# A change to a kernel

A Trainium2 kernel in Tile for eight cores. Each change is traced through the code before it is run; then its result is given, and at the end why.

## The inputs

From the reference program:

~~~python
D_MODEL = 1024
BATCH = 1
SEQ = 256
DEPTH = 2
N_A_LAYERS = DEPTH // 2
N_B_LAYERS = DEPTH - N_A_LAYERS
A_CHUNK = 128
A_GROUPS = 8
A_WIDTH = 2 * D_MODEL
A_GROUP_DIM = A_WIDTH // A_GROUPS
B_HEADS = 16
B_HEAD_DIM = D_MODEL // B_HEADS
B_BLOCK = 256
B_TOPK = 3
B_QCHUNK = 32
N_EXPERTS = 64
TOP_K = 8
N_GROUPS = 8
TOPK_GROUPS = 4
EXPERT_DIM = 256
SHARED_DIM = 256
ROUTED_SCALE = 2.5
MOE_ROW_BLOCK = 128
RMS_EPS = 1e-6
LN_EPS = 1e-5
NEG_INF = -1e30
kernel_name = 'hybrid_gmlp_moba_moe_yoco'
_drawn_inputs = setup_float32
def setup_float32(seed: int = 0) -> dict:
    key = jax.random.key(0)
    ks = jax.random.split(key, 32)
    f32 = jnp.float32
    def nrm(k, shape, s):
        return jax.random.normal(k, shape, f32) * s
    D = D_MODEL
    return {
        'x': nrm(ks[0], (BATCH, SEQ, D), 1.0),
        'c': nrm(ks[1], (BATCH, D), 1.0),
        'ada_w': nrm(ks[2], (DEPTH, D, 6 * D), 0.2 * D ** -0.5),
        'ada_b': nrm(ks[3], (DEPTH, 6 * D), 0.02),
        'norm_mix': 1.0 + nrm(ks[4], (DEPTH, D), 0.02),
        'norm_ffn': 1.0 + nrm(ks[5], (DEPTH, D), 0.02),
        'a_w_in': nrm(ks[6], (N_A_LAYERS, D, 2 * A_WIDTH), D ** -0.5),
        'a_b_in': nrm(ks[7], (N_A_LAYERS, 2 * A_WIDTH), 0.02),
        'a_ln_g': 1.0 + nrm(ks[8], (N_A_LAYERS, A_WIDTH), 0.02),
        'a_ln_b': nrm(ks[9], (N_A_LAYERS, A_WIDTH), 0.02),
        'a_w_s': nrm(ks[10], (N_A_LAYERS, A_GROUPS, A_CHUNK, A_CHUNK), 0.5 * A_CHUNK ** -0.5),
        'a_b_s': 1.0 + nrm(ks[11], (N_A_LAYERS, A_GROUPS, A_CHUNK), 0.02),
        'a_w_out': nrm(ks[12], (N_A_LAYERS, A_WIDTH, D), A_WIDTH ** -0.5),
        'kv_norm': 1.0 + nrm(ks[13], (D,), 0.02),
        'kv_ada_w': nrm(ks[14], (D, 2 * D), 0.2 * D ** -0.5),
        'kv_ada_b': nrm(ks[15], (2 * D,), 0.02),
        'kv_w_k': nrm(ks[16], (D, D), D ** -0.5),
        'kv_w_v': nrm(ks[17], (D, D), D ** -0.5),
        'b_w_q': nrm(ks[18], (N_B_LAYERS, D, D), D ** -0.5),
        'b_w_o': nrm(ks[19], (N_B_LAYERS, D, D), D ** -0.5),
        'moe_router': nrm(ks[20], (DEPTH, D, N_EXPERTS), D ** -0.5),
        'moe_bias': nrm(ks[21], (DEPTH, N_EXPERTS), 0.01),
        'moe_w_gate': nrm(ks[22], (DEPTH, N_EXPERTS, D, EXPERT_DIM), D ** -0.5),
        'moe_w_up': nrm(ks[23], (DEPTH, N_EXPERTS, D, EXPERT_DIM), D ** -0.5),
        'moe_w_down': nrm(ks[24], (DEPTH, N_EXPERTS, EXPERT_DIM, D), EXPERT_DIM ** -0.5),
        'sh_w_gate': nrm(ks[25], (DEPTH, D, SHARED_DIM), D ** -0.5),
        'sh_w_up': nrm(ks[26], (DEPTH, D, SHARED_DIM), D ** -0.5),
        'sh_w_down': nrm(ks[27], (DEPTH, SHARED_DIM, D), SHARED_DIM ** -0.5),
        'final_norm': 1.0 + nrm(ks[28], (D,), 0.02),
    }
def setup_float32(seed=0):
    import zlib
    import numpy as np
    out = dict(_drawn_inputs(seed))
    spreads = {}
    factors = {'norm_mix': 8.0,
     'norm_ffn': 3.374,
     'a_b_in': 8.0,
     'a_ln_g': 8.0,
     'a_ln_b': 8.0,
     'a_b_s': 8.0,
     'kv_norm': 8.0,
     'kv_ada_w': 3.145,
     'kv_ada_b': 8.0,
     'final_norm': 2.739}
    for name, (base, spread) in spreads.items():
        noise = np.random.default_rng([zlib.crc32(name.encode()), seed]).standard_normal(out[name].shape)
        drawn = base * np.exp(spread * noise) if base else spread * noise
        out[name] = __import__('jax').numpy.asarray(drawn.astype(out[name].dtype))
    for name, factor in factors.items():
        out[name] = (out[name] * factor).astype(out[name].dtype)
    return out
def setup_inputs():
    return {k: jnp.asarray(v).astype(jnp.bfloat16) for k, v in setup_float32(0).items()}
~~~

## The kernel

This version passes the check below. Lines that stand in the diff are not repeated here, as marked.

~~~python
from contextlib import ExitStack
from concourse import mybir, bass
BF = mybir.dt.bfloat16
F16 = mybir.dt.float16
F32 = mybir.dt.float32
AF = mybir.ActivationFunctionType
ALU = mybir.AluOpType
# ... lines 8 to 14 stand in the diff
        "ada_w": (None, W, None),
        "kv_ada_w": (W, None),
        "a_ln_g": (None, W),
        "a_ln_b": (None, W),
        "a_w_s": (None, W, None, None),
        "a_b_s": (None, W, None),
        "a_w_out": (None, W, None),
        "kv_w_k": (None, W),
        "kv_w_v": (None, W),
        "b_w_q": (None, None, W),
        "b_w_o": (None, W, None),
        "moe_w_gate": (None, W, None, None),
        "moe_w_up": (None, W, None, None),
        "moe_w_down": (None, W, None, None),
        "sh_w_gate": (None, None, W),
        "sh_w_up": (None, None, W),
        "sh_w_down": (None, W, None),
    }
def kernel(tc, ins, outs):
    nc = tc.nc
    es = ExitStack()
    with es:
        cst = es.enter_context(tc.tile_pool(name="cst", bufs=1))
        exp = es.enter_context(tc.tile_pool(name="exp", bufs=NEXP))
        wk = es.enter_context(tc.tile_pool(name="wk", bufs=2))
        ps = es.enter_context(tc.tile_pool(name="ps", bufs=4, space=bass.MemoryType.PSUM))
        pacc = es.enter_context(tc.tile_pool(name="pacc", bufs=1, space=bass.MemoryType.PSUM))
        def T(shape, dt, name):
            return cst.tile(shape, dt, name=name)
        adaA_d = T([128, 8, 16], F32, "adaA_d")
# ... lines 45 to 59 stand in the diff
            inc = cc.remote_dma_broadcast_einops(dst[:], src, remote_sem=s, repeat="R p f -> S p R f")
            cc.wait_inc(s, inc, acquire=[dst[:]])
        def agk(dst, src):
            s = next(semi)
            inc = cc.remote_dma_broadcast_einops(dst[:].rearrange("p k (r t) -> p k r t", r=8), src, remote_sem=s, repeat="R p k f -> S p k R f")
            cc.wait_inc(s, inc, acquire=[dst[:]])
        def a2a(dst, src):
            s = next(semi)
            inc = cc.remote_dma_broadcast_einops(dst[:], src, remote_sem=s, rearrange="R p S f -> S p R f")
            cc.wait_inc(s, inc, acquire=[dst[:]])
        chain = []
# ... lines 71 to 136 stand in the diff
            u = t[:, 2048:4096].rearrange("p (k f) -> p k f", k=8)
            d = t[:, 4096:6144].rearrange("p (f n) -> p f n", f=2)
            bulk(g, ins["moe_w_gate"][l, e].rearrange("(k p) f -> p k f", p=128))
            bulk(u, ins["moe_w_up"][l, e].rearrange("(k p) f -> p k f", p=128))
            bulk(d, ins["moe_w_down"][l, e].rearrange("(f p) n -> p f n", p=128))
            return g, u, d
        ident = T([128, 128], F16, "ident")
        identb = T([128, 128], BF, "identb")
        onesb = T([128, 128], BF, "onesb")
        one_row = T([1, 128], BF, "one_row")
        epsc = T([128, 1], F32, "epsc")
        cmask = T([128, 128], BF, "cmask")
        sel = T([8, 8, 128], F16, "sel")
        nc.gpsimd.memset(ident[:], 0.0)
        nc.gpsimd.affine_select(out=ident[:], in_=ident[:], compare_op=ALU.not_equal, fill=1.0, base=0, pattern=[[-1, 128]], channel_multiplier=1)
        nc.vector.memset(onesb[:], 1.0)
        nc.vector.memset(one_row[:], 1.0)
        nc.vector.memset(epsc[:], 1e-6)
        mhalf = T([128, 1], F32, "mhalf")
        nc.vector.memset(mhalf[:], -0.5)
        nc.vector.tensor_copy(out=identb[:], in_=ident[:])
        nc.gpsimd.memset(cmask[:], 0.0)
        nc.gpsimd.affine_select(out=cmask[:], in_=cmask[:], compare_op=ALU.is_ge, fill=-1e30, base=0, pattern=[[-1, 128]], channel_multiplier=1)
        nc.gpsimd.memset(sel[:], 0.0)
        nc.gpsimd.affine_select(out=sel[:], in_=sel[:], compare_op=ALU.not_equal, fill=1.0, base=0, pattern=[[-1, 8], [0, 128]], channel_multiplier=1)
        def bank(name):
            return ps.tile([128, 512], F32, name=name, tag="bk")
        def bankh(name, dt=F16):
            return ps.tile([128, 1024], dt, name=name, tag="bk")
        p = bank("p_c")
        nc.tensor.matmul(out=p[:, 0:1], lhsT=crow[:], rhs=one_row[:, 0:1], start=True, stop=True)
        cth = T([128, 1], F32, "cth")
        ccol = T([128, 1], F32, "ccol")
        csil = T([128, 1], F16, "csil")
        nc.vector.tensor_copy(out=ccol[:], in_=p[:, 0:1])
        nc.scalar.activation(out=cth[:], in_=ccol[:], func=AF.Tanh, scale=0.5)
        nc.vector.tensor_scalar(out=cth[:], in0=cth[:], scalar1=0.5, scalar2=0.5, op0=ALU.mult, op1=ALU.add)
        nc.vector.tensor_mul(out=csil[:], in0=cth[:], in1=ccol[:])
        def ada_part(dst_sb, wtile, c0, n, o0=0):
# ... lines 176 to 185 stand in the diff
        vc = T([128, 166], F32, "vc")
        nc.vector.tensor_copy(out=vc[:], in_=p[:, 0:166])
        V2 = 128
        mod = T([128, 112], F32, "mod")
        def ada_sum(dst, c0, n, bias0):
            t = wk.tile([128, 64], F32, name=f"as{c0}", tag="adas")
            nc.vector.tensor_reduce(out=t[:, 0:n], in_=dst[:].rearrange("p r c -> p c r"), axis=AX.X, op=ALU.add)
            if isinstance(bias0, int):
                nc.vector.tensor_add(out=mod[:, c0 : c0 + n], in0=t[:, 0:n], in1=vc[:, bias0 : bias0 + n])
            else:
                for a, b0, m in bias0:
                    nc.vector.tensor_add(out=mod[:, c0 + a : c0 + a + m], in0=t[:, a : a + m], in1=vc[:, b0 : b0 + m])
# ... lines 198 to 209 stand in the diff
        h0 = early[0][:, 4096:6144].bitcast(F16).rearrange("p (t d) -> p t d", t=8)
        for half in range(2):
            p = bankh(f"p_x{half}")
            pv = p[:].rearrange("p (k t) -> p k t", k=4)
            for kk in range(4):
                k = half * 4 + kk
                for t in range(2):
                    nc.tensor.transpose(out=pv[:, kk, t * 128 : (t + 1) * 128], in_=xn[:, t, k * 128 : (k + 1) * 128], identity=ident[:])
            for kk in range(4):
                k = half * 4 + kk
                if kk % 2 == 0:
                    nc.vector.tensor_scalar(out=h0[:, k, :], in0=pv[:, kk, :], scalar1=Amix[:, k : k + 1], scalar2=mod[:, k : k + 1], op0=ALU.mult, op1=ALU.add)
                else:
                    nc.scalar.activation(out=h0[:, k, :], in_=pv[:, kk, :], func=AF.Identity, scale=Amix[:, k : k + 1], bias=mod[:, k : k + 1])
        xT = T([128, 8, 32], F32, "xT")
        p = bankh("p_xo", BF)
        for k in range(8):
            nc.tensor.transpose(out=p[:, k * 32 : (k + 1) * 32], in_=xo[:, k * 128 : (k + 1) * 128], identity=identb[0:32, 0:32])
        nc.vector.tensor_copy(out=xT[:].rearrange("p k t -> p (k t)"), in_=p[:, 0:256])
        wT = T([128, 128], BF, "wT")
        p = bankh("p_ws", BF)
        nc.tensor.transpose(out=p[:, 0:128], in_=wsr[:], identity=identb[:])
        nc.vector.tensor_copy(out=wT[:], in_=p[:, 0:128])
        nc.gpsimd.affine_select(out=wT[:], in_=wT[:], compare_op=ALU.is_ge, fill=0.0, base=0, pattern=[[1, 128]], channel_multiplier=-1)
        Cb = T([128, 2, 128], F32, "Cb")
        p = bank("p_cb")
        for d in range(2):
            nc.tensor.matmul(out=p[:, d * 128 : (d + 1) * 128], lhsT=Lb[:, d * 128 : (d + 1) * 128], rhs=wT[:], start=True, stop=False)
            nc.tensor.matmul(out=p[:, d * 128 : (d + 1) * 128], lhsT=one_row[:], rhs=bsrow[:], start=False, stop=True)
        nc.vector.tensor_copy(out=Cb[:].rearrange("p a b -> p (a b)"), in_=p[:, 0:256])
        v = T([128, 2, 256], F32, "v")
        bst = T([128, 2, 6], F32, "bst")
        for t in range(2):
            p = bank(f"p_gv{t}")
            for k in range(8):
# ... lines 245 to 252 stand in the diff
            for k in range(8):
                nc.tensor.matmul(out=p[:, 0:256], lhsT=winu[:, k, d * 128 : (d + 1) * 128], rhs=h0[:, k, :], start=(k == 0), stop=(k == 7))
            nc.scalar.activation(out=u[:, d, :], in_=p[:, 0:256], func=AF.Gelu_apprx_tanh, bias=vc[:, V2 + 36 + d : V2 + 37 + d])
        vn = T([128, 2, 256], F16, "vn")
        mv = T([128, 2, 2], F32, "mv")
        rs2 = T([128, 2], F32, "rs2")
        for t in range(2):
            bnc = wk.tile([128, 8, 6], F32, name=f"bnc{t}", tag="bnc")
            nc.vector.tensor_copy(out=bnc[:], in_=bn_d[:, :, t * 6 : (t + 1) * 6])
            nc.vector.bn_aggr(out=mv[:, t, :], in_=bnc[:])
            nc.vector.tensor_scalar(out=rs2[:, t : t + 1], in0=mv[:, t, 1:2], scalar1=1e-5, scalar2=None, op0=ALU.add)
            nc.gpsimd.tensor_tensor(out=rs2[:, t : t + 1], in0=rs2[:, t : t + 1], in1=mhalf[:], op=ALU.pow)
            nc.vector.tensor_scalar(out=vn[:, t, :], in0=v[:, t, :], scalar1=mv[:, t, 0:1], scalar2=rs2[:, t : t + 1], op0=ALU.subtract, op1=ALU.mult)
        y = T([128, 2, 256], F16, "y")
        for d in range(2):
            p = bank(f"p_sv{d}")
            for t in range(2):
                nc.tensor.matmul(out=p[:, t * 128 : (t + 1) * 128], lhsT=vn[:, t, d * 128 : (d + 1) * 128], rhs=wT[:], start=True, stop=True)
            tmp = wk.tile([128, 2, 128], F32, name=f"svt{d}", tag="svt")
            nc.vector.scalar_tensor_tensor(
                out=tmp[:], in0=p[:, 0:256].rearrange("p (a b) -> p a b", a=2), scalar=vc[:, V2 + 32 + d : V2 + 33 + d],
                in1=Cb[:, d : d + 1, :].broadcast_to([128, 2, 128]), op0=ALU.mult, op1=ALU.add)
            nc.vector.tensor_mul(out=y[:, d, :], in0=tmp[:].rearrange("p a b -> p (a b)"), in1=u[:, d, :])
        adaB_s = T([128, 32], F32, "adaB_s")
        ada_part(adaB_s, adw, 16, 32)
        ag(adaB_d, adaB_s[:])
# ... lines 279 to 294 stand in the diff
            for r in range(8):
                nc.tensor.matmul(out=p[:, 0:256], lhsT=ident[:], rhs=dst[:, r, :], start=(r == 0), stop=(r == 7))
            x2 = T([128, 8, 32], F32, f"xT{i}")
            nc.vector.tensor_add(out=x2[:].rearrange("p k t -> p (k t)"), in0=p[:, 0:256], in1=xT_cur[0][:].rearrange("p k t -> p (k t)"))
            xT_cur[0] = x2
        xT_cur = [xT]
        pacc_t = pacc.tile([128, 2048], F32, name="acc_g", tag="acc")
        for D in range(8):
            for d in range(2):
                nc.tensor.matmul(out=pacc_t[:, D * 256 : (D + 1) * 256], lhsT=wout[:, d, D * 128 : (D + 1) * 128], rhs=y[:, d, :], start=(d == 0 and D % 2 == 0), stop=(d == 1), skip_group_check=True)
        evac_gate(lambda D: pacc_t[:, D * 256 : (D + 1) * 256], 16, po[0])
        exchange(rs_d[0], 0, po[0])
        def rms_bc(i):
            x = xT_cur[0]
            sq = wk.tile([128, 8, 32], BF, name=f"sq{i}", tag="sq")
            nc.vector.tensor_mul(out=sq[:], in0=x[:], in1=x[:])
            p = bank(f"p_ss{i}")
            for k in range(8):
                nc.tensor.matmul(out=p[:, 0:32], lhsT=onesb[:], rhs=sq[:, k, :], start=(k == 0), stop=(k == 7))
            rs = wk.tile([128, 32], F32, name=f"rs{i}", tag="rsr")
            nc.scalar.activation(out=rs[:], in_=p[:, 0:32], func=AF.Ln, scale=1.0 / 1024, bias=epsc[:])
            nc.scalar.activation(out=rs[:], in_=rs[:], func=AF.Exp, scale=-0.5)
# ... lines 317 to 393 stand in the diff
                for k in range(8):
                    nc.tensor.matmul(out=p[0:32, j * 256 : (j + 1) * 256], lhsT=w[:, k, :], rhs=hv[:, k], start=(k == 0), stop=(k == 7))
            sga = T([32, 256], F16, f"sga{l}")
            sact = T([32, 256], F16, f"sact{l}")
            nc.scalar.activation(out=sga[:], in_=p[0:32, 0:256], func=AF.Silu)
            nc.vector.tensor_mul(out=sact[:], in0=sga[:], in1=p[0:32, 256:512])
            acc = pacc.tile([128, 2048], F32, name=f"acc{l}", tag="acc")
            for D in range(8):
                nc.tensor.matmul(out=acc[:, D * 256 : (D + 1) * 256], lhsT=shd[l][:, D * 128 : (D + 1) * 128], rhs=sact[:], start=(D % 2 == 0), stop=False, skip_group_check=True)
            for e in range(8):
                g, uu, d = wts[e]
                pg = bank(f"p_g{l}{e}")
                pu = bank(f"p_u{l}{e}")
                for w, pp in ((g, pg), (uu, pu)):
                    for f in range(2):
                        for k in range(8):
                            nc.tensor.matmul(out=pp[:, f * 256 : (f + 1) * 256], lhsT=w[:, k, f * 128 : (f + 1) * 128], rhs=hv[:, k], start=(k == 0), stop=(k == 7))
                sg = wk.tile([128, 2, 256], F16, name=f"sg{l}{e}", tag="sg")
                a1 = wk.tile([128, 2, 256], F16, name=f"a1{l}{e}", tag="a1")
                nc.scalar.activation(out=sg[:].rearrange("p a b -> p (a b)"), in_=pg[:], func=AF.Silu)
                nc.gpsimd.tensor_mul(out=sg[:], in0=sg[:], in1=Wb[:, e : e + 1, :].broadcast_to([128, 2, 256]))
                nc.vector.tensor_mul(out=a1[:].rearrange("p a b -> p (a b)"), in0=sg[:].rearrange("p a b -> p (a b)"), in1=pu[:])
                for D in range(8):
                    for f in range(2):
# ... lines 418 to 439 stand in the diff
        ag(adaC_d, adaC_s[:])
        ada_sum(adaC_d, 48, 64, [(0, 48, 48), (48, V2, 16)])
        nc.vector.scalar_tensor_tensor(out=Affn[1][:], in0=mod[:, 80:88], scalar=1.0, in1=vc[:, 120:128], op0=ALU.add, op1=ALU.mult)
        Aq = T([128, 8], F32, "Aq")
        Akv = T([128, 8], F32, "Akv")
        nc.vector.scalar_tensor_tensor(out=Aq[:], in0=mod[:, 56:64], scalar=1.0, in1=vc[:, 104:112], op0=ALU.add, op1=ALU.mult)
        nc.vector.scalar_tensor_tensor(out=Akv[:], in0=mod[:, 104:112], scalar=1.0, in1=vc[:, V2 + 16 : V2 + 24], op0=ALU.add, op1=ALU.mult)
        B16 = T([128, 16], F16, "B16")
        nc.vector.tensor_copy(out=B16[:, 0:8], in_=mod[:, 48:56])
        nc.vector.tensor_copy(out=B16[:, 8:16], in_=mod[:, 96:104])
        wf = {}
        p = bank("p_qb")
        qb = T([128, 3], F32, "qb")
        for j, (nm, A, b0) in enumerate((("q", Aq, 0), ("k", Akv, 8), ("v", Akv, 8))):
            f = T([128, 8, 128], F16, f"wf{nm}")
            nc.gpsimd.tensor_mul(out=f[:], in0=qkvo[nm][:], in1=A[:].unsqueeze(2).broadcast_to([128, 8, 128]))
            wf[nm] = f
            for k in range(8):
                nc.tensor.matmul(out=p[:, j : j + 1], lhsT=qkvo[nm][:, k, :], rhs=B16[:, b0 + k : b0 + k + 1], start=(k == 0), stop=(k == 7))
        nc.vector.tensor_copy(out=qb[:], in_=p[:, 0:3])
        xnn = norm_mod(2, None, None)
        agk(ag_d[1], xnn[:])
        xv = ag_d[1][:]
        qk = {}
        for j, nm in enumerate(("q", "k")):
            p = bank(f"p_{nm}")
            for k in range(8):
                nc.tensor.matmul(out=p[:, 0:256], lhsT=wf[nm][:, k, :], rhs=xv[:, k], start=(k == 0), stop=(k == 7))
            t = T([128, 256], F16, f"{nm}T")
            nc.vector.tensor_scalar(out=t[:], in0=p[:, 0:256], scalar1=qb[:, j : j + 1], scalar2=None, op0=ALU.add)
            qk[nm] = t
        vt = T([128, 2, 128], F16, "vt")
        p = bank("p_vt")
        for t in range(2):
            for k in range(8):
                nc.tensor.matmul(out=p[:, t * 128 : (t + 1) * 128], lhsT=xv[:, k, 128 * t : 128 * t + 128], rhs=wf["v"][:, k, :], start=(k == 0), stop=(k == 7))
        nc.vector.tensor_copy(out=vt[:].rearrange("p a b -> p (a b)"), in_=p[:, 0:256])
        po_o = bank("p_oT")
        nmx = T([128, 4], F32, "nmx")
        psum_ = T([128, 4], F32, "psums")
        for hh in range(2):
            for qt in range(2):
                n = 128 * (qt + 1)
                c = hh * 2 + qt
                sl = slice(hh * 64, hh * 64 + 64)
                p = bank(f"p_s{c}")
                nc.tensor.matmul(out=p[:, 0:n], lhsT=qk["q"][sl, qt * 128 : (qt + 1) * 128], rhs=qk["k"][sl, 0:n], start=True, stop=False, skip_group_check=True)
                nc.tensor.matmul(out=p[:, n - 128 : n], lhsT=identb[:], rhs=cmask[:], start=False, stop=True, skip_group_check=True)
                nc.vector.tensor_reduce(out=nmx[:, c : c + 1], in_=p[:, 0:n], axis=AX.X, op=ALU.max)
                nc.vector.tensor_scalar(out=nmx[:, c : c + 1], in0=nmx[:, c : c + 1], scalar1=-0.125, scalar2=None, op0=ALU.mult)
                P = wk.tile([128, 256], F16, name=f"P{c}", tag="P", bufs=4)
                nc.scalar.activation(out=P[:, 0:n], in_=p[:, 0:n], func=AF.Exp, scale=0.125, bias=nmx[:, c : c + 1], accum_out=psum_[:, c : c + 1])
                nc.vector.reciprocal(out=psum_[:, c : c + 1], in_=psum_[:, c : c + 1])
                nc.vector.tensor_scalar(out=P[:, 0:n], in0=P[:, 0:n], scalar1=psum_[:, c : c + 1], scalar2=None, op0=ALU.mult)
                pt = bankh(f"p_pt{c}")
                for j in range(qt + 1):
                    nc.tensor.transpose(out=pt[:, j * 128 : (j + 1) * 128], in_=P[:, j * 128 : (j + 1) * 128], identity=ident[:])
                PT = wk.tile([128, 256], F16, name=f"PT{c}", tag="PT", bufs=4)
                nc.vector.tensor_copy(out=PT[:, 0:n], in_=pt[:, 0:n])
                for j in range(qt + 1):
                    nc.tensor.matmul(out=po_o[sl, qt * 128 : (qt + 1) * 128], lhsT=vt[:, j, sl], rhs=PT[:, j * 128 : (j + 1) * 128], start=(j == 0), stop=(j == qt), skip_group_check=True)
        oT = T([128, 256], F16, "oT")
        nc.vector.tensor_scalar(out=oT[:], in0=po_o[:, 0:256], scalar1=qb[:, 2:3], scalar2=None, op0=ALU.add)
        acc = pacc.tile([128, 2048], F32, name="acc_o", tag="acc")
        for D in range(8):
# ... lines 505 to 511 stand in the diff
            nc.tensor.transpose(out=p[0:32, k * 128 : (k + 1) * 128], in_=o[:, k, :], identity=ident[:])
        ob = T([32, 1024], BF, "ob")
        nc.vector.tensor_copy(out=ob[:], in_=p[0:32, :])
        ag(fin_d, ob[:])
        nc.sync.dma_start(out=outs[0][0].rearrange("(r p) d -> p r d", p=32), in_=fin_d)
~~~

## The check

Each version is built for the chip and then run in the instruction-level simulator with its race detector on. The run must end, and the outputs must be finite and agree with the reference within bounds. A version can fail by a data race, a semaphore race, a deadlock, NaN or inf, wrong values, a read of memory that it has not written, or a refusal by the build. The simulator fills memory that was never written with NaN and refuses most reads of bytes that still belong to an earlier tile. Tile gives a tile its slot at its first write; tiles of one tag take their slots in the order in which the code first writes them, while other ready work may be reordered; a deadlock over slots is found when the kernel is built. The race detector takes semaphore waits and drains, with what follows from them, as order. Queue order serves between TensorE's matmuls and transposes, except in the row-tile case below; on another engine it does not order a compute instruction's write after an earlier compute instruction's read, whatever the distance. It also counts as data races, when nothing orders them, two engines on one PSUM bank and 32-partition quadrant, reads included; two matmuls from different row tiles of one tiling mode into one bank and quadrant; and two Pool instructions in which different Q7 cores both read or both write the same 16 partitions, the cores being counted from each operand's start partition. A wait on an engine's compute instruction covers its earlier compute instructions. Most reads of SBUF or PSUM bytes last written under another tensor's name are refused, padding included.

## Change 1, to the kernel above

~~~diff
--- before.py
+++ after.py
@@ -8,7 +8,7 @@
 AX = mybir.AxisListType
 W = ("core_a", "core_b", "hbm")
 G = [list(range(8))]
-NEXP = 6
+NEXP = 9
 def input_shard_spec():
     return {
         "c": (None, W),
@@ -45,15 +45,15 @@
         adaB_d = T([128, 8, 32], F32, "adaB_d")
         adaC_d = T([128, 8, 64], F32, "adaC_d")
         bn_d = T([128, 8, 12], F32, "bn_d")
+        wt_d = [T([8, 8, 32], F16, f"wt_d{l}") for l in range(2)]
         XB = T([128, 4, 2048], F16, "XB")
-        XC = T([128, 3, 2048], F16, "XC")
         def xv_(t, i):
             return t[:, i, :].rearrange("p (a b) -> p a b", a=8)
-        ag_d = [xv_(XB, 0), xv_(XB, 1), xv_(XC, 0)]
-        rs_d = [xv_(XB, 2), xv_(XB, 3), xv_(XC, 1), xv_(XC, 2)]
+        ag_d = [xv_(XB, 0), xv_(XB, 1), xv_(XB, 0)]
+        rs_d = [xv_(XB, 2), xv_(XB, 3), xv_(XB, 2), xv_(XB, 3)]
         fin_d = XB[0:32].rearrange("p a b -> p (a b)").bitcast(BF).rearrange("p (r d) -> p r d", r=8)
-        shared = [adaA_d, adaB_d, adaC_d, bn_d, XB, XC]
-        cc = es.enter_context(tc.collective(replica_groups=G, shared_outs=[t[:] for t in shared], sems=12))
+        shared = [adaA_d, adaB_d, adaC_d, bn_d, *wt_d, XB]
+        cc = es.enter_context(tc.collective(replica_groups=G, shared_outs=[t[:] for t in shared], sems=14))
         semi = iter(cc.sems)
         def ag(dst, src):
             s = next(semi)
@@ -71,66 +71,65 @@
         def load(out, in_, q=None):
             i = (q or nc.sync).dma_start(out=out, in_=in_)
             return i
+        SYNC = mybir.DependencyInfo(mybir.DependencyClass.Sync, mybir.DependencyReason.DATA)
+        NOSYNC = mybir.DependencyInfo(mybir.DependencyClass.NoSync, mybir.DependencyReason.DATA)
+        gates = []
+        def gate(inst):
+            gates.append(inst)
         def bulk(out, in_):
             i = nc.sync.dma_start(out=out, in_=in_)
-            if len(chain) >= 3:
-                tc.add_manual_dep(i.ins, chain[-3].ins.name, mybir.DependencyInfo(mybir.DependencyClass.Sync, mybir.DependencyReason.DATA), reason="pace")
+            for g in gates:
+                tc.add_manual_dep(i.ins, g.ins.name, SYNC, reason="pace")
+            gates.clear()
+            if chain:
+                tc.add_manual_dep(i.ins, chain[-1].ins.name, NOSYNC, reason="order")
             chain.append(i)
             return i
         crow = T([1, 128], BF, "crow")
-        load(crow[:], ins["c"][:, :])
+        bulk(crow[:], ins["c"][:, :])
         early = [exp.tile([128, 6144], BF, name=f"early{i}", tag="ex") for i in range(2)]
+        adw = exp.tile([128, 6144], BF, name="adw0", tag="ex")
+        adw_src = ins["ada_w"][0]
+        bulk(adw[:, 0:2048], adw_src[:, 0:2048])
         xt = early[0][:, 0:2048].rearrange("p (t d) -> p t d", t=2)
         bulk(xt, ins["x"][0].rearrange("(t p) d -> p t d", p=128))
         vec1 = T([128, 128], BF, "vec1")
         load(vec1[0:96, :], ins["ada_b"].rearrange("l (r c) -> (l r) c", c=128), nc.scalar)
         load(vec1[96:112, :], ins["norm_mix"].rearrange("l (r c) -> (l r) c", c=128), nc.scalar)
         load(vec1[112:128, :], ins["norm_ffn"].rearrange("l (r c) -> (l r) c", c=128), nc.scalar)
-        adw = exp.tile([128, 6144], BF, name="adw0", tag="ex")
-        adw_src = ins["ada_w"][0]
-        bulk(adw[:, 0:2048], adw_src[:, 0:2048])
         pid_sp = nc.sync.partition_id()
         w_in = ins["a_w_in"][0].rearrange("(k p) n -> p k n", p=128)
         winu = early[1][:, 0:2048].rearrange("p (k n) -> p k n", k=8)
         winv = early[1][:, 2048:4096].rearrange("p (k n) -> p k n", k=8)
-        bulk(winv, w_in[:, :, bass.ds(pid_sp * 256 + 2048, 256)])
-        bulk(winu, w_in[:, :, bass.ds(pid_sp * 256, 256)])
+        wout = early[1][:, 4096:6144].rearrange("p (k n) -> p k n", k=2)
         vec2 = T([38, 128], BF, "vec2")
+        b_in = ins["a_b_in"][0].rearrange("(r c) -> r c", c=128)
+        bulk(vec2[36:38, :], b_in[bass.ds(pid_sp * 2, 2), :])
+        bvrow = T([1, 256], BF, "bvrow")
+        bulk(bvrow[:], ins["a_b_in"][:, bass.ds(pid_sp * 256 + 2048, 256)])
         load(vec2[0:16, :], ins["kv_ada_b"].rearrange("(r c) -> r c", c=128), nc.scalar)
         load(vec2[16:24, :], ins["kv_norm"].rearrange("(r c) -> r c", c=128), nc.scalar)
         load(vec2[24:32, :], ins["final_norm"].rearrange("(r c) -> r c", c=128), nc.scalar)
         load(vec2[32:34, :], ins["a_ln_g"][0].rearrange("(r c) -> r c", c=128), nc.scalar)
         load(vec2[34:36, :], ins["a_ln_b"][0].rearrange("(r c) -> r c", c=128), nc.scalar)
-        b_in = ins["a_b_in"][0].rearrange("(r c) -> r c", c=128)
-        load(vec2[36:38, :], b_in[bass.ds(pid_sp * 2, 2), :])
-        bvrow = T([1, 256], BF, "bvrow")
-        load(bvrow[:], ins["a_b_in"][:, bass.ds(pid_sp * 256 + 2048, 256)])
+        wsr = T([128, 128], BF, "wsr")
+        bsrow = T([1, 128], BF, "bsrow")
+        Lb = T([128, 256], BF, "Lb")
         xo = T([32, 1024], BF, "xo")
-        load(xo[:], ins["x"][0, bass.ds(pid_sp * 32, 32), :])
-        wsr = T([128, 128], BF, "wsr")
-        load(wsr[:], ins["a_w_s"][0, 0], nc.scalar)
-        bsrow = T([1, 128], BF, "bsrow")
-        load(bsrow[:], ins["a_b_s"][0], nc.scalar)
-        Lb = T([128, 256], BF, "Lb")
-        load(Lb[:], ins["a_ln_b"][0:1, :].broadcast_to([128, 256]), nc.scalar)
-        wout = early[1][:, 4096:6144].rearrange("p (k n) -> p k n", k=2)
-        bulk(wout, ins["a_w_out"][0].rearrange("(d p) n -> p d n", p=128))
-        bulk(adw[:, 2048:6144], adw_src[:, 2048:6144])
         rt, mbias, shg, shu, shd = [], [], [], [], []
         for l in range(2):
             r = T([128, 8, 64], BF, f"rt{l}")
-            b = T([128, 64], BF, f"mb{l}")
+            b = T([32, 64], BF, f"mb{l}")
             sg = T([128, 8, 32], BF, f"shg{l}")
             su = T([128, 8, 32], BF, f"shu{l}")
             sd = T([32, 1024], BF, f"shd{l}")
             rt.append(r), mbias.append(b), shg.append(sg), shu.append(su), shd.append(sd)
         def load_moe_small(l):
-            load(rt[l][:], ins["moe_router"][l].rearrange("(k p) n -> p k n", p=128))
-            load(mbias[l][:], ins["moe_bias"][l : l + 1, :].broadcast_to([128, 64]))
-            load(shg[l][:], ins["sh_w_gate"][l].rearrange("(k p) n -> p k n", p=128))
-            load(shu[l][:], ins["sh_w_up"][l].rearrange("(k p) n -> p k n", p=128))
-            load(shd[l][:], ins["sh_w_down"][l])
-        load_moe_small(0)
+            bulk(rt[l][:], ins["moe_router"][l].rearrange("(k p) n -> p k n", p=128))
+            bulk(mbias[l][:], ins["moe_bias"][l : l + 1, :].broadcast_to([32, 64]))
+            bulk(shg[l][:], ins["sh_w_gate"][l].rearrange("(k p) n -> p k n", p=128))
+            bulk(shu[l][:], ins["sh_w_up"][l].rearrange("(k p) n -> p k n", p=128))
+            bulk(shd[l][:], ins["sh_w_down"][l])
         def load_expert(l, e):
             t = exp.tile([128, 6144], BF, name=f"ex{l}{e}", tag="ex")
             g = t[:, 0:2048].rearrange("p (k f) -> p k f", k=8)
@@ -176,10 +175,18 @@
             p = bank(f"p_ada{c0}")
             for j in range(n):
                 nc.tensor.matmul(out=p[:, j : j + 1], lhsT=wtile[:, (c0 + j) * 128 : (c0 + j + 1) * 128], rhs=csil[:], start=True, stop=True)
-            nc.vector.tensor_copy(out=dst_sb[:, o0 : o0 + n], in_=p[:, 0:n])
+            return nc.vector.tensor_copy(out=dst_sb[:, o0 : o0 + n], in_=p[:, 0:n])
         adaA_s = T([128, 16], F32, "adaA_s")
-        ada_part(adaA_s, adw, 0, 16)
+        g0 = ada_part(adaA_s, adw, 0, 16)
         ag(adaA_d, adaA_s[:])
+        gate(g0)
+        bulk(winv, w_in[:, :, bass.ds(pid_sp * 256 + 2048, 256)])
+        bulk(winu, w_in[:, :, bass.ds(pid_sp * 256, 256)])
+        bulk(wsr[:], ins["a_w_s"][0, 0])
+        bulk(bsrow[:], ins["a_b_s"][0])
+        bulk(Lb[:], ins["a_ln_b"][0:1, :].broadcast_to([128, 256]))
+        bulk(xo[:], ins["x"][0, bass.ds(pid_sp * 32, 32), :])
+        bulk(adw[:, 2048:4096], adw_src[:, 2048:4096])
         p = bankh("p_v1", BF)
         nc.tensor.transpose(out=p[:, 0:128], in_=vec1[:], identity=identb[:])
         nc.tensor.transpose(out=p[:, 128:166], in_=vec2[:], identity=identb[0:38, 0:38])
@@ -198,12 +205,16 @@
         ada_sum(adaA_d, 0, 16, 0)
         Amix = T([128, 8], F32, "Amix")
         nc.vector.scalar_tensor_tensor(out=Amix[:], in0=mod[:, 8:16], scalar=1.0, in1=vc[:, 96:104], op0=ALU.add, op1=ALU.mult)
+        junk = T([128, 1024], BF, "junk")
+        junk2 = T([128, 1024], BF, "junk2")
         xn = early[0][:, 2048:4096].bitcast(F16).rearrange("p (t d) -> p t d", t=2)
         ssx = T([128, 2], F32, "ssx")
         rsx = T([128, 2], F32, "rsx")
         for t in range(2):
-            junk = wk.tile([128, 1024], BF, name=f"junk{t}", tag="junk")
-            nc.scalar.activation(out=junk[:], in_=xt[:, t, :], func=AF.Square, accum_out=ssx[:, t : t + 1])
+            if t == 0:
+                nc.scalar.activation(out=junk[:], in_=xt[:, t, :], func=AF.Square, accum_out=ssx[:, t : t + 1])
+            else:
+                nc.vector.scalar_tensor_tensor(out=junk2[:], in0=xt[:, t, :], scalar=1.0, in1=xt[:, t, :], op0=ALU.mult, op1=ALU.mult, accum_out=ssx[:, t : t + 1])
             nc.vector.tensor_scalar(out=rsx[:, t : t + 1], in0=ssx[:, t : t + 1], scalar1=1.0 / 1024, scalar2=1e-6, op0=ALU.mult, op1=ALU.add)
             nc.gpsimd.tensor_tensor(out=rsx[:, t : t + 1], in0=rsx[:, t : t + 1], in1=mhalf[:], op=ALU.pow)
             nc.vector.tensor_scalar(out=xn[:, t, :], in0=xt[:, t, :], scalar1=rsx[:, t : t + 1], scalar2=None, op0=ALU.mult)
@@ -245,8 +256,12 @@
                 nc.tensor.matmul(out=p[:, 0:256], lhsT=h0[:, k, t * 128 : (t + 1) * 128], rhs=winv[:, k, :], start=(k == 0), stop=False)
             nc.tensor.matmul(out=p[:, 0:256], lhsT=one_row[:], rhs=bvrow[:], start=False, stop=True)
             nc.scalar.activation(out=v[:, t, :], in_=p[:, 0:256], func=AF.Gelu_apprx_tanh)
-            nc.vector.bn_stats(out=bst[:, t, :], in_=v[:, t, :])
+            gb = nc.vector.bn_stats(out=bst[:, t, :], in_=v[:, t, :])
         ag(bn_d, bst[:].rearrange("p a b -> p (a b)"))
+        gate(gb)
+        bulk(adw[:, 4096:6144], adw_src[:, 4096:6144])
+        bulk(wout, ins["a_w_out"][0].rearrange("(d p) n -> p d n", p=128))
+        load_moe_small(0)
         u = T([128, 2, 256], F16, "u")
         for d in range(2):
             p = bank(f"p_gu{d}")
@@ -279,16 +294,19 @@
         ada_sum(adaB_d, 16, 32, 16)
         Affn = [T([128, 8], F32, f"Affn{l}") for l in range(2)]
         nc.vector.scalar_tensor_tensor(out=Affn[0][:], in0=mod[:, 32:40], scalar=1.0, in1=vc[:, 112:120], op0=ALU.add, op1=ALU.mult)
-        po = [T([128, 8, 8, 32], F16, f"po{i}") for i in range(2)]
-        npo = [0]
-        def evac_gate(src_of, gcol, dst):
+        po1 = T([128, 8, 8, 32], F16, "po")
+        po = [po1, po1]
+        def evac_gate(src_of, gcol, dst, post=None):
+            last = {}
             for D in range(8):
                 o = dst[:, :, D, :]
                 i = src_of(D).rearrange("p (s t) -> p s t", s=8)
                 if D % 2 == 0:
-                    nc.vector.tensor_scalar(out=o, in0=i, scalar1=mod[:, gcol + D : gcol + D + 1], scalar2=None, op0=ALU.mult)
+                    last[0] = nc.vector.tensor_scalar(out=o, in0=i, scalar1=mod[:, gcol + D : gcol + D + 1], scalar2=None, op0=ALU.mult)
                 else:
-                    nc.scalar.activation(out=o, in_=i, func=AF.Copy, scale=mod[:, gcol + D : gcol + D + 1])
+                    last[1] = nc.scalar.activation(out=o, in_=i, func=AF.Copy, scale=mod[:, gcol + D : gcol + D + 1])
+            gate(last[0])
+            gate(last[1])
         def exchange(dst, i, pv):
             a2a(dst, pv[:].rearrange("p s k t -> p s (k t)"))
             p = bank(f"p_rs{i}")
@@ -317,77 +335,76 @@
             return rs
         def bck(col):
             return col.unsqueeze(2).broadcast_to([128, 8, 32])
-        def norm_mod(i, A, B):
+        def norm_mod(i, A, B, f32=False):
             x = xT_cur[0]
             rs = rms_bc(i)
             h = T([128, 8, 32], F16, f"hn{i}")
-            t1 = wk.tile([128, 8, 32], F32, name=f"nm{i}", tag="nm")
+            src = x
             if A is not None:
-                nc.vector.tensor_mul(out=t1[:], in0=x[:], in1=bck(A))
-                src = t1
-            else:
-                src = x
+                src = wk.tile([128, 8, 32], F32, name=f"nm{i}", tag="nm")
+                nc.gpsimd.tensor_mul(out=src[:], in0=x[:], in1=bck(A))
             rb = rs[:].unsqueeze(1).broadcast_to([128, 8, 32])
-            if B is not None:
-                t2 = wk.tile([128, 8, 32], F32, name=f"nm2{i}", tag="nm2")
-                nc.vector.tensor_mul(out=t2[:], in0=src[:], in1=rb)
-                nc.vector.tensor_add(out=h[:], in0=t2[:], in1=bck(B))
-            else:
+            if B is None:
                 nc.vector.tensor_mul(out=h[:], in0=src[:], in1=rb)
-            return h
-        pid_v = nc.vector.partition_id()
-        def moe(l, agd, rsd, i, wts):
-            h = norm_mod(i, Affn[l][:], mod[:, 48 * l + 24 : 48 * l + 32])
+                return h
+            t2 = wk.tile([128, 8, 32], F32, name=f"nm2{i}", tag="nm2")
+            nc.vector.tensor_mul(out=t2[:], in0=src[:], in1=rb)
+            gate(nc.vector.tensor_add(out=h[:], in0=t2[:], in1=bck(B)))
+            h32 = wk.tile([128, 8, 32], F32, name=f"h32{i}", tag="h32")
+            nc.gpsimd.tensor_add(out=h32[:], in0=t2[:], in1=bck(B))
+            return h, h32
+        def moe(l, agd, rsd, i, wts, after_h, after_w):
+            h, h32 = norm_mod(i, Affn[l][:], mod[:, 48 * l + 24 : 48 * l + 32], f32=True)
             agk(agd, h[:])
+            after_h()
             hv = agd[:]
+            rt32 = wk.tile([128, 8, 64], F32, name=f"rt32{l}", tag="rt32", bufs=1)
+            nc.gpsimd.tensor_copy(out=rt32[:], in_=rt[l][:])
             pr = bank(f"p_rt{l}")
-            for t in range(2):
-                for k in range(8):
-                    nc.tensor.matmul(out=pr[:, t * 64 : (t + 1) * 64], lhsT=hv[:, k, 128 * t : 128 * t + 128], rhs=rt[l][:, k, :], start=(k == 0), stop=(k == 7))
-            b2 = T([128, 64], F32, f"b2_{l}")
-            nc.vector.tensor_scalar(out=b2[:], in0=mbias[l][:], scalar1=2.0, scalar2=1.0, op0=ALU.mult, op1=ALU.add)
-            th = T([128, 2, 64], F32, f"th{l}")
-            nc.scalar.activation(out=th[:].rearrange("p a b -> p (a b)"), in_=pr[:, 0:128], func=AF.Tanh, scale=0.5)
-            c2 = T([128, 2, 64], F32, f"c2{l}")
-            s2 = T([128, 2, 64], F32, f"s2{l}")
-            nc.vector.tensor_add(out=c2[:], in0=th[:], in1=b2[:].unsqueeze(1).broadcast_to([128, 2, 64]))
-            nc.vector.tensor_scalar(out=s2[:], in0=th[:], scalar1=1.0, scalar2=None, op0=ALU.add)
-            m1 = T([128, 16], F32, f"m1{l}")
-            m2 = T([128, 16], F32, f"m2{l}")
-            eq = T([128, 16, 8], F32, f"eq{l}")
-            c2g = c2[:].rearrange("p a (g e) -> p (a g) e", e=8)
+            for k in range(8):
+                nc.tensor.matmul(out=pr[0:32, 0:64], lhsT=h32[:, k, :], rhs=rt32[:, k, :], start=(k == 0), stop=(k == 7))
+            b2 = T([32, 64], F32, f"b2_{l}")
+            nc.gpsimd.tensor_scalar(out=b2[:], in0=mbias[l][:], scalar1=2.0, scalar2=1.0, op0=ALU.mult, op1=ALU.add)
+            th = T([32, 64], F32, f"th{l}")
+            nc.scalar.activation(out=th[:], in_=pr[0:32, 0:64], func=AF.Tanh, scale=0.5)
+            c2 = T([32, 64], F32, f"c2{l}")
+            s2 = T([32, 64], F32, f"s2{l}")
+            nc.vector.tensor_add(out=c2[:], in0=th[:], in1=b2[:])
+            nc.gpsimd.tensor_scalar(out=s2[:], in0=th[:], scalar1=1.0, scalar2=None, op0=ALU.add)
+            m1 = T([32, 8], F32, f"m1{l}")
+            m2 = T([32, 8], F32, f"m2{l}")
+            eq = T([32, 8, 8], F32, f"eq{l}")
+            c2g = c2[:].rearrange("p (g e) -> p g e", e=8)
             nc.vector.tensor_reduce(out=m1[:], in_=c2g, axis=AX.X, op=ALU.max)
-            nc.vector.tensor_tensor(out=eq[:], in0=c2g, in1=m1[:].unsqueeze(2).broadcast_to([128, 16, 8]), op=ALU.is_equal)
+            nc.vector.tensor_tensor(out=eq[:], in0=c2g, in1=m1[:].unsqueeze(2).broadcast_to([32, 8, 8]), op=ALU.is_equal)
             nc.vector.scalar_tensor_tensor(out=eq[:], in0=eq[:], scalar=-1e30, in1=c2g, op0=ALU.mult, op1=ALU.add)
             nc.vector.tensor_reduce(out=m2[:], in_=eq[:], axis=AX.X, op=ALU.max)
             nc.vector.tensor_add(out=m1[:], in0=m1[:], in1=m2[:])
-            Wm = T([128, 2, 64], F32, f"Wm{l}")
-            mx = T([128, 4, 8], F32, f"mx{l}")
-            pen = T([128, 16], F32, f"pen{l}")
-            den = T([128, 2], F32, f"den{l}")
-            for t in range(2):
-                g8 = m1[:, t * 8 : (t + 1) * 8]
-                nc.vector.max(out=mx[:, t, :], in_=g8)
-                pt = pen[:, t * 8 : (t + 1) * 8]
-                nc.vector.tensor_scalar(out=pt, in0=g8, scalar1=mx[:, t, 3:4], scalar2=1.0, op0=ALU.is_ge, op1=ALU.subtract)
-                ct = c2[:, t, :].rearrange("p (g e) -> p g e", e=8)
-                nc.vector.scalar_tensor_tensor(out=ct, in0=pt.unsqueeze(2).broadcast_to([128, 8, 8]), scalar=1e30, in1=ct, op0=ALU.mult, op1=ALU.add)
-                nc.vector.max(out=mx[:, 2 + t, :], in_=c2[:, t, :])
-                nc.vector.scalar_tensor_tensor(out=Wm[:, t, :], in0=c2[:, t, :], scalar=mx[:, 2 + t, 7:8], in1=s2[:, t, :], op0=ALU.is_ge, op1=ALU.mult, accum_out=den[:, t : t + 1])
+            Wm = T([32, 64], F32, f"Wm{l}")
+            mx = T([32, 2, 8], F32, f"mx{l}")
+            pen = T([32, 8], F32, f"pen{l}")
+            den = T([32, 1], F32, f"den{l}")
+            nc.vector.max(out=mx[:, 0, :], in_=m1[:])
+            nc.vector.tensor_scalar(out=pen[:], in0=m1[:], scalar1=mx[:, 0, 3:4], scalar2=1.0, op0=ALU.is_ge, op1=ALU.subtract)
+            nc.vector.scalar_tensor_tensor(out=c2g, in0=pen[:].unsqueeze(2).broadcast_to([32, 8, 8]), scalar=1e30, in1=c2g, op0=ALU.mult, op1=ALU.add)
+            nc.vector.max(out=mx[:, 1, :], in_=c2[:])
+            nc.vector.scalar_tensor_tensor(out=Wm[:], in0=c2[:], scalar=mx[:, 1, 7:8], in1=s2[:], op0=ALU.is_ge, op1=ALU.mult, accum_out=den[:])
             nc.vector.reciprocal(out=den[:], in_=den[:])
-            Wl = T([128, 2, 8], F16, f"Wl{l}")
-            for t in range(2):
-                nc.vector.tensor_scalar(out=Wl[:, t, :], in0=Wm[:, t, bass.ds(pid_v * 8, 8)], scalar1=den[:, t : t + 1], scalar2=2.5, op0=ALU.mult, op1=ALU.mult)
+            Wl = T([32, 64], F16, f"Wl{l}")
+            nc.vector.tensor_scalar(out=Wl[:], in0=Wm[:], scalar1=den[:], scalar2=2.5, op0=ALU.mult, op1=ALU.mult)
             p = bankh(f"p_wt{l}")
-            for t in range(2):
-                nc.tensor.transpose(out=p[0:8, t * 128 : (t + 1) * 128], in_=Wl[:, t, :], identity=ident[:])
-            WT = T([8, 256], F16, f"WT{l}")
-            nc.vector.tensor_copy(out=WT[:], in_=p[0:8, 0:256])
-            Wb = T([128, 8, 256], F16, f"Wb{l}")
+            for S in range(8):
+                nc.tensor.transpose(out=p[0:8, S * 32 : (S + 1) * 32], in_=Wl[:, S * 8 : (S + 1) * 8], identity=ident[0:32, 0:32])
+            wts_s = T([8, 8, 32], F16, f"wts{l}")
+            gate(nc.vector.tensor_copy(out=wts_s[:].rearrange("p a b -> p (a b)"), in_=p[0:8, 0:256]))
+            a2a(wt_d[l], wts_s[:])
+            after_w()
+            WT = wt_d[l][:].rearrange("p a b -> p (a b)")
+            Wb = wk.tile([128, 8, 256], F16, name=f"Wb{l}", tag="Wb", bufs=1)
             for e2 in range(4):
                 p = bank(f"p_wb{l}{e2}")
                 for j in range(2):
-                    nc.tensor.matmul(out=p[:, j * 256 : (j + 1) * 256], lhsT=sel[:, 2 * e2 + j, :], rhs=WT[:], start=True, stop=True)
+                    nc.tensor.matmul(out=p[:, j * 256 : (j + 1) * 256], lhsT=sel[:, 2 * e2 + j, :], rhs=WT, start=True, stop=True)
                 nc.vector.tensor_copy(out=Wb[:, 2 * e2 : 2 * e2 + 2, :].rearrange("p a b -> p (a b)"), in_=p[:, :])
             p = bank(f"p_sh{l}")
             for j, w in enumerate((shg[l], shu[l])):
@@ -418,22 +435,31 @@
                         nc.tensor.matmul(out=acc[:, D * 256 : (D + 1) * 256], lhsT=d[:, f, D * 128 : (D + 1) * 128], rhs=a1[:, f, :], start=False, stop=(e == 7 and f == 1), skip_group_check=True)
             evac_gate(lambda D: acc[:, D * 256 : (D + 1) * 256], 48 * l + 40, po[(i) % 2])
             exchange(rsd, i, po[i % 2])
-        w0 = [load_expert(0, e) for e in range(8)]
-        adw1 = exp.tile([128, 6144], BF, name="adw1", tag="ex")
-        kvw = T([128, 2048], BF, "kvw")
-        bulk(adw1[:, 0:4096], ins["ada_w"][1][:, 0:4096])
-        bulk(adw1[:, 4096:6144], ins["ada_w"][1][:, 4096:6144])
-        bulk(kvw[:], ins["kv_ada_w"][:, :])
-        qkvo = {}
-        for nm, src in (("q", ins["b_w_q"][0]), ("k", ins["kv_w_k"]), ("v", ins["kv_w_v"])):
-            t = T([128, 8, 128], BF, f"w{nm}")
-            bulk(t[:], src.rearrange("(k p) n -> p k n", p=128))
-            qkvo[nm] = t
-        wo = T([128, 1024], BF, "wo")
-        bulk(wo[:], ins["b_w_o"][0])
-        load_moe_small(1)
-        moe(0, ag_d[0], rs_d[1], 1, w0)
-        w1 = [load_expert(1, e) for e in range(8)]
+        w0, w1 = [], []
+        later = {}
+        def after_h0():
+            w0.append(load_expert(0, 0))
+        def after_w0():
+            for e in range(1, 8):
+                w0.append(load_expert(0, e))
+            adw1 = exp.tile([128, 6144], BF, name="adw1", tag="ex")
+            bulk(adw1[:, 0:4096], ins["ada_w"][1][:, 0:4096])
+            bulk(adw1[:, 4096:6144], ins["ada_w"][1][:, 4096:6144])
+            at = exp.tile([128, 6144], BF, name="attw", tag="ex")
+            bulk(at[:, 0:2048], ins["kv_ada_w"][:, :])
+            for j, (nm, src) in enumerate((("q", ins["b_w_q"][0]), ("k", ins["kv_w_k"]), ("v", ins["kv_w_v"]))):
+                t = at[:, 2048 + j * 1024 : 3072 + j * 1024].rearrange("p (k n) -> p k n", k=8)
+                bulk(t, src.rearrange("(k p) n -> p k n", p=128))
+                later[nm] = t
+            bulk(at[:, 5120:6144], ins["b_w_o"][0])
+            later["o"] = at[:, 5120:6144]
+            later["kv"] = at[:, 0:2048]
+            later["ada"] = adw1
+            load_moe_small(1)
+        moe(0, ag_d[0], rs_d[1], 1, w0, after_h0, after_w0)
+        gates.clear()
+        adw1, kvw, qkvo, wo = later["ada"], later["kv"], later, later["o"]
+        w1 += [load_expert(1, e) for e in range(8)]
         adaC_s = T([128, 64], F32, "adaC_s")
         ada_part(adaC_s, adw1, 0, 48)
         ada_part(adaC_s, kvw, 0, 16, 48)
@@ -505,7 +531,7 @@
             nc.tensor.matmul(out=acc[:, D * 256 : (D + 1) * 256], lhsT=wo[:, D * 128 : (D + 1) * 128], rhs=oT[:], start=True, stop=True)
         evac_gate(lambda D: acc[:, D * 256 : (D + 1) * 256], 48 + 16, po[0])
         exchange(rs_d[2], 2, po[0])
-        moe(1, ag_d[2], rs_d[3], 3, w1)
+        moe(1, ag_d[2], rs_d[3], 3, w1, lambda: gates.clear(), lambda: gates.clear())
         o = norm_mod(4, vc[:, V2 + 24 : V2 + 32], None)
         p = bankh("p_fin")
         for k in range(8):
~~~

### Trace

1. Hunks in order.
- `NEXP` 6→9: slots of tag `ex`.
- `XC` goes; `ag_d[2]`, `rs_d[2]`, `rs_d[3]` become XB slots 0, 2, 3; `wt_d` added; sems 12→14.
- Loads: `bulk` takes `gates` and a NoSync chain; `crow`, `adw`, small loads reordered; `mbias` becomes [32,64].
- `ada_part` returns its copy; gates `g0` and `gb`; `adw[:, 2048:6144]` split in two.
- RMS of x: `junk` on ScalarE, `junk2` on VectorE.
- `po` becomes one buffer; `evac_gate` gates.
- `norm_mod` also gives fp32 `h32`; the router runs on 32 local tokens; weights travel by `a2a(wt_d[l], ...)`.
- Expert loads move into callbacks; kv/q/k/v/o weights share one `ex` tile `at`; moe 1 gets clearing callbacks.

2. Semaphores. Uses of `next(semi)`: `ag` for adaA, bn, adaB, adaC, fin = 5; `agk` = 3; `a2a` in exchange = 4; `wt_d` = 2. The sum is 14, as declared, each used once.

3. Slots of `ex`. First writes in order: adw0, early0, early1, ex00..ex05 make 9. ex06, ex07 and adw1 take the slots of adw0, early0, early1, whose last reads (`ada_part` B, `winu`, `wout`) all precede moe 0 in the data flow. `at` is number 13 and needs ex00 released. ex00's readers need, of the expert loads, only those of ex00, which are earlier in the chain, so expert 0 runs. Then ex10..ex16 take ex01..ex07, and ex17 takes adw1 after `ada_part(adaC_s, adw1, 0, 48)`, which needs no later load. `at` stays live to the `wo` matmuls and nobody needs its slot: 21 tiles, 12 releases needed, available without it. There is no cycle.

4. Gates. `gate(g0)` holds winv until the adaA copy, which needs only crow and adw[:, 0:2048]; both were issued earlier. `gate(gb)` holds adw[:, 4096:] and wout until `bn_stats`, which needs winv, bvrow and h0, loaded earlier. The gates of `evac_gate` and `h` land on ex00, and the `wts_s` copy on ex01. No gated load feeds its own gate.

5. First writers. vec2 rows 0..37 are still all written. adw columns 0:2048, 2048:4096 and 4096:6144 cover `ada_part(adaB_s, adw, 16, 32)`. `w0` is passed empty but filled by `after_h()` and `after_w()` before `wts[e]`; `later` holds q, k, v, o, kv, ada before its use.

6. Space per partition: `ex` grows 3·12288 = 36864. Gone are XC 12288, kvw 4096, q/k/v 6144, wo 2048, one po 4096, one Wb 4096, and about 2.5 KB of router tiles. New are rt32 2048, h32 2048, wt_d and wts 2048. Net growth is some 8 KB; the full total cannot be formed from the visible lines, and the named tiles leave room below 208 KiB.

7. Router shapes. `lhsT=h32[:, k, :]` [128,32] with `rhs=rt32[:, k, :]` [128,64], both fp32, gives pr[0:32, 0:64], 8 steps in one group. `nc.vector.max` gets 8 and 64 values. Transposes put Wl[:, S*8:S*8+8] into p[0:8, S*32:...], F16, even aligned runs. For S=0, 3, 7 these are experts 0-7, 24-31, 56-63, and dst `[p, R, f]` gives token R*32+f, matching `hv`. The values agree with the old route, in better precision. The inputs of the new GpSimd instructions (x, Affn or vc, t2, mod, th, mbias, rt) all lie in SBUF and start at partition 0.

8. `junk2`: two SBUF inputs at the same start partition, fp32 accumulator, same form as the existing `den` accumulation with op1 mult. Sound.

9. One `po`: can an evacuation overwrite bytes a previous a2a still sends? Evacuation 1 follows `agk(ag_d[0])`, for which every peer sent an h computed from an exchange 0 that included this core's po. Those sends were therefore finished. Evacuations 2 and 3 sit likewise behind agk 1 and 2.

10. XB reuse across cores. `ag_d[2]` over `ag_d[0]`: a peer sends it after exchange 2, which needs this core's attention output, after moe 0 read slot 0. `rs_d[2]` over `rs_d[0]`: the sender has passed agk 1, which needs this core's x after exchange 0. `rs_d[3]` over `rs_d[1]`: the sender has passed agk 2, needing this core's x after exchange 1. All three close by data.

11. `fin_d = XB[0:32]` spans all four slots: 8192 elements, sender r at r*1024. Slot 3 is columns 6144..8191, so senders 6 and 7 write there. Formerly `rs_d[3]` lay in XC and could not meet it. Now exchange 3 reads it with `rhs=dst[:, r, :]`, r=0..7. Take core 6 as sender and core 0 as receiver. Core 6 needs only that core 0 *sent* its a2a 3; then come core 6's own sum, `norm_mod(4)`, transposes, `ob`, and `ag(fin_d, ob[:])`. Core 0's matmuls on slot 3 may still be running, or still waiting for another peer. No collective separates core 0's read from core 6's remote write: `wait_inc(s, inc, acquire=[dst[:]])` orders the receiver after data arrives, not the sender after the receiver's read. Slot 2 (senders 4, 5) held `rs_d[2]`, whose reads precede core 0's agk 2, so only slot 3 is exposed.

12. Would something close it? Core 0's own dependency tracking orders its local instructions only. A ready handshake inside the collective call would close it, but the visible helpers have none: each uses one fresh semaphore and one wait for incoming data. The Trainium skill does not say. This remains the main uncertainty.

13. Weighing: slots, gates, router values and po close. The unordered pair left is the final gather from cores 6 and 7 against the exchange 3 reads of XB slot 3, partitions 0-31. The forecast is a data race, unless the collective makes senders wait for the receiver's buffer.

Verdict before the run: it fails with a data race (chance of passing: 40 in 100).

### Result

The version was refused by the build.

~~~text
ValueError: Not enough space for pool "wk" with 24.125 kb per partition, max_allocated=0 in MemoryType.SB. There was 23.1875 kb per partition left
Pool allocated at kernel.py:44
~~~

## Trying a fix

The message says pool "wk" needs 24.125 kb per partition and 23.1875 kb is left, so 960 bytes are missing. Counted from the code in bytes, buffers included: adas 512, bnc 384, svt 2048, sq 1024, rsr 256, nm, nm2 and h32 2048 each, rt32 2048, Wb 4096, sg, a1, P and PT 2048 each. The sum is 24704, exactly 24.125 kb. The change removed junk's 4096 but added h32, rt32 and Wb, 8192, while `NEXP = 9` took 36864 from the rest. A repair must free 960 bytes. Only norm_mod(1) and norm_mod(3) write h32 and nm2, a whole MoE layer apart, so their second buffers serve nothing; one buffer each frees 2048 bytes and keeps all nine `ex` slots and the separate junk tiles.

~~~diff
--- before.py
+++ after.py
@@ -348,8 +348,8 @@
                 nc.vector.tensor_mul(out=h[:], in0=src[:], in1=rb)
                 return h
-            t2 = wk.tile([128, 8, 32], F32, name=f"nm2{i}", tag="nm2")
+            t2 = wk.tile([128, 8, 32], F32, name=f"nm2{i}", tag="nm2", bufs=1)
             nc.vector.tensor_mul(out=t2[:], in0=src[:], in1=rb)
             gate(nc.vector.tensor_add(out=h[:], in0=t2[:], in1=bck(B)))
-            h32 = wk.tile([128, 8, 32], F32, name=f"h32{i}", tag="h32")
+            h32 = wk.tile([128, 8, 32], F32, name=f"h32{i}", tag="h32", bufs=1)
             nc.gpsimd.tensor_add(out=h32[:], in0=t2[:], in1=bck(B))
             return h, h32
~~~

The pool falls to 22656 bytes, 22.125 kb, against 23.1875 kb left, a margin of 1088 bytes. The second t2 and h32 wait only for moe 0's additions and router matmuls, which precede moe 1 in the data flow, so no slot cycle arises. The open risk is the pair of step 11: the final gather from cores 6 and 7 against exchange 3's reads of XB slot 3, harmless only if the collective makes senders wait for the receiver. Chance of passing: 62 in 100.

The patched version failed with a data race.

~~~text
concourse.bass_interp.WorkerRaceCondition: Worker process crashed during simulation: 1 (exit code 1), 2 (exit code 1), 3 (exit code 1), 4 (exit code 1), 5 (exit code 1), 6 (exit code 1), 7 (exit code 1), 8 (exit code 1)
Worker 1 raised bass_rust.RaceCondition: Multi-core race on XB_115: prior op issued by core 0, current op issued by core 6 (detected on core 0)
WRITE(XB_115) without proper synchronization with prior op READ(XB_115) which is core 0 PE instruction #2374, but this WRITE is only synchronized with core 0 PE instructions through #2372.
Prior Instruction I-1961 :  PE Matmult wait:S[DMAHOSTGEN1_88]>=64 out=[dt.float32@p_rs3_1960_set:[[512, 128], [1, 256]]] in=[dt.float16@XB_115_set+6144:[[8192, 128], [1, 256]], dt.float16@ident_155_set:[[128, 128], [1, 128]]] start_tensor_calc=True stop_tensor_calc=False tile_size=(128, 128) tile_position=(0, 0) ldweights=False  layer=timed_kernel
[cut]
~~~

### A second try, on top of the first

The first fault is gone: the build went through, and a race it hid shows, the one step 11 found. Read I-1961, p_rs3 of `exchange`, takes `XB_115_set+6144` with start True, so sender 0's part of slot 3; core 6 writes it through `fin_d`, ordered behind core 0's PE only to #2372, while the read is #2374. The lines at fault are `rs_d` with `xv_(XB, 3)` as fourth entry and `XB[0:32]` over all slots. Exchange 3 needs bytes outside the gather: a fifth slot of 4096 bytes, leaving all other sharing as it is. A further handshake would add a collective. The 4096 bytes come from junk and junk2, never read: they fit in the h0 part of early[0], which is written only after both sums.

~~~diff
--- before.py
+++ after.py
@@ -47,10 +47,10 @@
         bn_d = T([128, 8, 12], F32, "bn_d")
         wt_d = [T([8, 8, 32], F16, f"wt_d{l}") for l in range(2)]
-        XB = T([128, 4, 2048], F16, "XB")
+        XB = T([128, 5, 2048], F16, "XB")
         def xv_(t, i):
             return t[:, i, :].rearrange("p (a b) -> p a b", a=8)
         ag_d = [xv_(XB, 0), xv_(XB, 1), xv_(XB, 0)]
-        rs_d = [xv_(XB, 2), xv_(XB, 3), xv_(XB, 2), xv_(XB, 3)]
-        fin_d = XB[0:32].rearrange("p a b -> p (a b)").bitcast(BF).rearrange("p (r d) -> p r d", r=8)
+        rs_d = [xv_(XB, 2), xv_(XB, 3), xv_(XB, 2), xv_(XB, 4)]
+        fin_d = XB[0:32, 0:4].rearrange("p a b -> p (a b)").bitcast(BF).rearrange("p (r d) -> p r d", r=8)
         shared = [adaA_d, adaB_d, adaC_d, bn_d, *wt_d, XB]
         cc = es.enter_context(tc.collective(replica_groups=G, shared_outs=[t[:] for t in shared], sems=14))
@@ -206,6 +206,6 @@
         Amix = T([128, 8], F32, "Amix")
         nc.vector.scalar_tensor_tensor(out=Amix[:], in0=mod[:, 8:16], scalar=1.0, in1=vc[:, 96:104], op0=ALU.add, op1=ALU.mult)
-        junk = T([128, 1024], BF, "junk")
-        junk2 = T([128, 1024], BF, "junk2")
+        junk = early[0][:, 4096:5120]
+        junk2 = early[0][:, 5120:6144]
         xn = early[0][:, 2048:4096].bitcast(F16).rearrange("p (t d) -> p t d", t=2)
         ssx = T([128, 2], F32, "ssx")
~~~

The gather now covers slots 0 to 3, whose last reads (moe 1's hv, q/k/v, exchanges 2 and 1) all precede each core's send in exchange 3, which every final sender has awaited. Slot 4 is written once. Space is unchanged: 4096 bytes added, 2048 twice removed, margin 1088. The h0 writes follow both sums through xn. Remaining risks are a value error from the rewritten router or a later race that this one hid; both look smaller than the fault removed. Chance of passing: 84 in 100.

The patched version passed the check.

The passing run confirms that the patched version fits and that no race is reported in this check; it was not run on a chip. The patch cures both faults. It gives back one 4096-byte slot of the sharing that the change introduced, and gives up the second buffers of nm2 and h32. A small gather into a buffer of its own could order the final writes too, if what each core sends depends on its reads in exchange 3 and `ob` depends on what it receives. No run tested the move of junk and junk2 alone.

## Why change 1 failed

By the message, a pool's tags times their buffers must fit in what the earlier pools left. Before the change `NEXP = 6` kept `exp` 36864 bytes smaller, and `wk` needed 20608.

The second rule is the settled one on `cc.wait_inc`: it orders this core's later accesses to the acquired buffer and no peer's write into it. A peer's write over bytes still to be read here needs an order through something that depends on the read and that the peer has waited for, be it data or a signal. Before the change `rs_d[3]` lay in XC, outside `fin_d`.

On a chip. The build refuses this version, so no program exists and nothing reaches a chip.

The trace in hindsight. Step 6 failed. It said "the full total cannot be formed from the visible lines, and the named tiles leave room below 208 KiB"; the second half was asserted without a sum. The omitted lines stand in the diff, so every tile's shape is printed. Padded to 32 bytes, `cst` comes to 78496, `exp` to 110592 and `wk` to 24704: 213792 against 212992 for the Trainium skill's roughly 208 KiB (its page on SBUF), an overrun of 800 before any run. The message implies 960; the other 160 are not accounted for. The same step's "some 8 KB" is 6528 when recounted: it rightly counts one of the two old `Wb` tiles as gone, but books `wts` as new, where `wts` only replaces `WT` at the same size.

Step 11 held. The first try's run reported its race for core 6 as sender; core 7 is not named in the printed message. The doubt of step 12 is settled by that run: nothing in the collective held the sender back until the receiver had read. In the patched version exchange 3 reads slot 4, which `fin_d` leaves out.

Step 13 and the verdict were right that the version fails and wrong about the kind of the first failure: they left space out of the weighing, and the build refused the version. The forecast data race was real, but it could show only once the space was mended.

To carry over. When a change raises the buffer count of a large tag and pays for it by removing other tiles, add every pool's tags times buffers in bytes against the limit; a net growth of a few KiB is no reason to skip the sum. When a change folds receive buffers together, check for each remote write that the sender has received something that depends on the receiver's last read of those bytes.
